# A change to a kernel

A Trainium2 kernel in Tile. Each change is traced through the code before it is run; then its result is given, and at the end why.

## The inputs

From the reference program:

~~~python
D_MODEL = 1024
BATCH = 1
SEQ = 256
DEPTH = 1
CHUNK = 64
EPS = 1e-6
ROPE_THETA = 10000.0
A_HEADS = 8
A_DK = 64
A_DV = 64
CONV_K = 4
B_HEADS = 8
B_KV_HEADS = 2
B_HD = 64
IDX_HEADS = 8
IDX_HD = 64
TOPK_MAX = 256
N_GROUPS = 4
EXPERTS_PER_GROUP = 4
N_EXPERTS = N_GROUPS * EXPERTS_PER_GROUP
TOPK_IN_GROUP = 2
D_EXPERT = 256
A_QK_W = A_HEADS * A_DK
A_V_W = A_HEADS * A_DV
B_Q_W = B_HEADS * B_HD
B_KV_W = B_KV_HEADS * B_HD
CONV_W = 2 * A_QK_W + A_V_W
IN_SPLITS = (
    ("a_q", A_QK_W), ("a_k", A_QK_W), ("a_v", A_V_W), ("a_z", A_V_W),
    ("a_beta", A_HEADS), ("a_alpha", A_HEADS),
    ("b_q", B_Q_W), ("b_k", B_KV_W), ("b_v", B_KV_W),
    ("i_q", IDX_HEADS * IDX_HD), ("i_k", IDX_HD), ("i_w", IDX_HEADS),
    ("gate_a", D_MODEL), ("gate_b", D_MODEL),
)
D_IN = sum(n for _, n in IN_SPLITS)
PLE_DIM = 256
HG_HEADS = 4
HG_DK = 128
HG_DV = 128
HG_KW = HG_HEADS * HG_DK
HG_VW = HG_HEADS * HG_DV
HG_CHUNK = 64
FOX_HEADS = 8
FOX_DH = 64
FOX_BLOCK = 128
def setup_inputs(seed=0):
    out = dict(first_inputs(seed))
    for name, value in second_inputs(seed + 1).items():
        if name != "x":
            out[name + "_2"] = value
    return out
def setup_inputs(seed=0):
    import zlib
    import numpy as np
    out = dict(_drawn_inputs(seed))
    spreads = {}
    factors = {'b_gate': 7.952,
     'a_norm_g': 3.815,
     'norm2_g': 2.89,
     'b_router_expert': 4.98,
     'norm_mix_g_2': 5.257,
     'hg_lb_logits_2': 8.0,
     'hg_onorm_g_2': 8.0,
     'fox_q_norm_g_2': 8.0,
     'fox_k_norm_g_2': 8.0,
     'norm_ffn_g_2': 15.409,
     'norm_ple_g_2': 200.0,
     'w_ple_gate_2': 23.808,
     'p_2': 8.0,
     'w_ple_proj_2': 8.0}
    for name, (base, spread) in spreads.items():
        noise = np.random.default_rng([zlib.crc32(name.encode()), seed]).standard_normal(out[name].shape)
        drawn = base * np.exp(spread * noise) if base else spread * noise
        out[name] = jnp.asarray(drawn.astype(out[name].dtype))
    for name, factor in factors.items():
        out[name] = (out[name] * factor).astype(out[name].dtype)
    return out
~~~

## The kernel

This version passes the check below. Parts that the changes do not touch are left out, as marked.

~~~python
from contextlib import ExitStack, nullcontext
import numpy as np
import concourse.bass as bass
import concourse.tile as tile
from concourse import mybir
from concourse._compat import with_exitstack
F32 = mybir.dt.float32
F32R = mybir.dt.float32r
I32 = mybir.dt.int32
BF16 = mybir.dt.bfloat16
AF = mybir.ActivationFunctionType
ALU = mybir.AluOpType
AX = mybir.AxisListType
PSUM = bass.MemoryType.PSUM
S = 256
D = 1024
EPS = 1e-6
NEG = -1e30
CAP = 64
NE = 16
DFF = 2816
RAW = 1024
NACC = 3
NSM = {"a": 3, "b": 2}
# ... lines 25 to 27 left out
    same = (p[:, None] // 64) == (p[None, :] // 64)
# ... lines 29 to 59 left out
COFF, CST = _constants()
@with_exitstack
def body(ctx, tc, I, out, dbg=None):
    nc = tc.nc
    V, A, G, T, SY = nc.vector, nc.scalar, nc.gpsimd, nc.tensor, nc.sync
    dbg = dbg or {}
    cpool = ctx.enter_context(tc.tile_pool(name="cpool", bufs=1))
    wp = ctx.enter_context(tc.tile_pool(name="wp", bufs=3))
    bp = ctx.enter_context(tc.tile_pool(name="bp", bufs=12))
    sp = ctx.enter_context(tc.tile_pool(name="sp", bufs=6))
    psa = ctx.enter_context(tc.tile_pool(name="psa", bufs=2, space=PSUM))
    pss = ctx.enter_context(tc.tile_pool(name="pss", bufs=2, space=PSUM))
    cnt = [0]
    def nm(s):
        cnt[0] += 1
        return f"{s}{cnt[0]}"
# ... lines 76 to 80 left out
    def b4(shape, dt=F32, n="b"):
        return bp.tile(shape, dt, tag="b4", name=nm(n), bufs=12)
    def a4(shape, dt=F32, n="a"):
        return bp.tile(shape, dt, tag="a4", name=nm(n), bufs=8)
    def sg4(shape, dt=F32, n="sg"):
        return bp.tile(shape, dt, tag="sg", name=nm(n), bufs=4)
    def cv(n="cv"):
        return sp.tile([128, S], F32, tag="cv", name=nm(n), bufs=3)
    def f2(shape, dt=F32, n="f"):
        return sp.tile(shape, dt, tag="f2", name=nm(n), bufs=2)
    def b2(shape, dt=F32, n="c"):
        return sp.tile(shape, dt, tag="b2" + st[0], name=nm(n), bufs=NB2[st[0]])
    def b1(shape, dt=F32, n="d"):
        return sp.tile(shape, dt, tag="b1" + st[0], name=nm(n), bufs=NB1[st[0]])
    def tiny(shape, dt=F32, n="t"):
        n_el = int(np.prod(shape[1:]))
        if n_el > 64:
            return sp.tile(shape, dt, tag="t128", name=nm(n), bufs=4)
        tag, bufs = ("t16", N16) if n_el <= 16 else ("t64", N64)
        return sp.tile(shape, dt, tag=tag + st[0], name=nm(n), bufs=bufs[st[0]])
    def stream(name, g):
        old, st[0] = st[0], name
        for v in g:
            if v:
                break
        st[0] = old
    def acc():
        return psa.tile([128, 512], F32, tag="acc", name=nm("acc"), bufs=NACC)
    def sm():
        return pss.tile([128, 512], F32, tag="sm" + st[0], name=nm("sm"), bufs=NSM[st[0]])
    def show(name, ap, sl=None):
        if name in dbg:
            d = dbg[name]
            SY.dma_start(d if sl is None else d[sl], ap)
    def bcast_row(ap, n, off=0):
        return bass.AP(tensor=ap.tensor, offset=ap.offset + off, ap=[[0, 128], [1, n]])
    cst = cpool.tile([128, CST.shape[1]], F32, name="cst")
    def C(k):
        o, n = COFF[k]
        return cst[:, o:o + n]
    ident = C("ident")
    def gain_row(g):
        gb = b4([128, D], n="g")
        SY.dma_start(gb, bcast_row(g, D))
        return gb
    xt = [b4([128, D], n="x") for _ in range(2)]
    arow = sp.tile([56, 128], F32, tag="t128", name=nm("arow"), bufs=4)
# ... lines 128 to 133 left out
    def rsqrt(v, shape):
        return rsqrts([v], shape)[0]
# ... lines 136 to 151 left out
        for _ in range(3):
# ... lines 153 to 161 left out
    DE = float(D * EPS)
    def row_scale(ss):
        v = tiny([128, 1])
        V.scalar_tensor_tensor(v, ss[:, 0:1], DE, ss[:, 1:2], op0=ALU.add, op1=ALU.add)
        return scale_diag(rsqrt(v, [128, 1]))
    def scale_diag(y):
        dg = sp.tile([128, 128], F32, tag="dg", name=nm("dg"), bufs=2)
        inst = V.tensor_scalar(dg, ident, y, float(D ** 0.5), op0=ALU.mult, op1=ALU.mult)
        return y, dg, inst
    def square(x, q):
        junk = sp.tile([128, 512], F32, tag="junk", name=nm("junk"), bufs=1)
        return A.activation(junk, x, AF.Square, accum_out=q)
    def half(x, gb, o, q, hf):
        c = slice(hf * 512, (hf + 1) * 512)
        square(x[:, c], q[:, hf:hf + 1])
        V.tensor_tensor(o[:, c], x[:, c], gb[:, c], op=ALU.mult)
    class HT:
        def __init__(self, nb):
            self.x = [(a4 if nb > 8 and j < 8 else b4)([128, 2, 2, S], F32R, n="hx") for j in range(nb // 2)]
        def hi(self, k, a=0, b=S):
            return self.x[k // 2][:, k % 2, 0, a:b]
        def lo(self, k, a=0, b=S):
            return self.x[k // 2][:, k % 2, 1, a:b]
        def both(self, k):
            return self.x[k // 2][:, k % 2]
        def pair(self, j, i, a=0, b=S):
            return self.x[j][:, :, i, a:b]
    def norm_in(xg, ss):
        ht = HT(8)
        for t in range(2):
            norm_t(ht, t, xg[t], ss[t])
        return ht
    def norm_t(ht, t, xg, q):
        transpose_in({t: xg}, ht=ht, dg={t: row_scale(q)[1]}, ts=(t,))
    def split_psum(ps, hi, lo, g=None):
        if g is None:
            A.activation(hi, ps, AF.Copy)
            V.tensor_tensor(lo, ps, hi.bitcast(F32), op=ALU.subtract)
        else:
            A.activation(hi, ps, AF.Copy, scale=g)
            V.scalar_tensor_tensor(lo, ps, g, hi.bitcast(F32), op0=ALU.mult, op1=ALU.subtract)
    def transpose_in(y, nb=8, ht=None, g=None, dg=None, room=None, ts=(0, 1), js=(0, 1), gk=None):
        ht = ht or HT(nb)
        for t in ts:
# ... lines 206 to 224 left out
    def wraw():
        return wp.tile([128, RAW], F32, tag="raw", name=nm("raw"), bufs=4)
    held = []
    def after(inst):
        return tc.issue_after(inst.ins) if inst is not None else nullcontext()
    def wsplit(raw, n, eng=None):
        ha, hl, eng = held.pop(0) if held else (None, None, eng)
        hi = wp.tile([128, RAW], F32R, tag="whi", name=nm("whi"), bufs=4)
        with after(ha):
            A.activation(hi[:, :n], raw[:, :n], AF.Copy)
        lo = wp.tile([128, RAW], F32R, tag="wlo", name=nm("wlo"), bufs=4)
        with after(hl):
            (eng or V).tensor_tensor(lo[:, :n], raw[:, :n], hi[:, :n].bitcast(F32), op=ALU.subtract)
        return hi, lo
    def wload(src, a, n):
        raw = wraw()
        SY.dma_start(raw[:, :a * n].rearrange("p (a n) -> p a n", a=a), src)
        hi, lo = wsplit(raw, a * n)
        return (hi[:, :a * n].rearrange("p (a n) -> p a n", a=a),
                lo[:, :a * n].rearrange("p (a n) -> p a n", a=a))
    def kchunks(K, n):
        st = RAW // n
        return [(k0, min(st, K - k0)) for k0 in range(0, K, st)]
    def tload(w, c0, n, k0, kn):
        return wload(w[k0 * 128:(k0 + kn) * 128, c0:c0 + n].rearrange("(k p) c -> p k c", p=128), kn, n)
    def tm(ht, w, c0, n, emit, stag=False, ws=None):
        K = w.shape[0] // 128
        ps = [acc(), acc()]
        ch = kchunks(K, n)
        late = ch[-4:] if stag else []
        def load(k0, kn):
            return tload(w, c0, n, k0, kn)
        def mms(t, k0, kn, wh, wl):
            a, b = t * 128, (t + 1) * 128
            for k in range(kn):
                kk = k0 + k
                T.matmul(ps[t][:, :n], ht.hi(kk, a, b), wh[:, k], start=kk == 0, stop=False)
                T.matmul(ps[t][:, :n], ht.hi(kk, a, b), wl[:, k], start=False, stop=False)
                T.matmul(ps[t][:, :n], ht.lo(kk, a, b), wh[:, k], start=False, stop=kk == K - 1)
# ... lines 264 to 276 left out
        for _ in then:
            pass
    def fm(ht, w, c0, nb, emit, gb=2, wide=False):
        K = w.shape[0] // 128
# ... lines 281 to 309 left out
        A.activation(e, a, AF.Exp, scale=-1.0)
        d = tiny(shape)
        V.tensor_scalar(d, e, 2.0, None, op0=ALU.add)
# ... lines 313 to 315 left out
        V.tensor_tensor(z, e, r, op=ALU.mult)
        z2 = tiny(shape)
        V.tensor_tensor(z2, z, z, op=ALU.mult)
# ... lines 319 to 323 left out
        V.tensor_tensor(q, q, z, op=ALU.mult)
        V.scalar_tensor_tensor(o, x, 0.0, q, op0=ALU.max, op1=ALU.add)
    def to_ht(o, g=None):
        return transpose_in(o, 4, g=g)
    def finish_mix(w, c_gate, bias, hT):
        gates = []
        for br in range(2):
            sg = [sg4([128, 4, S]) for _ in range(2)]
            for hf in range(2):
                def em(f, ps, hf=hf, br=br, sg=sg):
                    blk = hf * 4 + f
                    bb = bias[:, br * 8 + blk:br * 8 + blk + 1] if bias is not None else 0.0
                    A.activation(sg[hf][:, f], ps, AF.Tanh, bias=bb, scale=0.5)
                fm(hT, w, c_gate + br * 1024 + hf * 512, 4, em, wide=True)
            gates.append(sg)
        return gates
    def merge(gates, mg, hB, wa, wb):
        for hf in range(2):
            def em(f, ps, hf=hf):
                g = gates[1][hf][:, f]
                V.scalar_tensor_tensor(g, g, 1.0, ps, op0=ALU.add, op1=ALU.mult)
# ... lines 345 to 348 left out
        for hf in range(2):
            def em(f, ps, hf=hf):
                m = gates[0][hf][:, f]
                V.scalar_tensor_tensor(m, m, 1.0, ps, op0=ALU.add, op1=ALU.mult)
                V.tensor_tensor(m, m, gates[1][hf][:, f], op=ALU.add)
                split_psum(m, ht.hi(4 * hf + f), ht.lo(4 * hf + f))
# ... lines 355 to 359 left out
        for hf in range(2):
            def em(t, ps, hf=hf):
                c = slice(hf * 512, (hf + 1) * 512)
                V.scalar_tensor_tensor(x[t][:, c], ps, scale, x[t][:, c], op0=ALU.mult, op1=ALU.add)
                if gb is None:
                    square(x[t][:, c], ss[t][:, hf:hf + 1])
                    return done(t, ss[t]) if hf else None
                half(x[t], gb, xg[t], ss[t], hf)
                return done(t, xg[t], ss[t]) if hf else None
            tm(ht, w, hf * 512, 512, em, stag=hf == 1)
    def keep(xs):
        def done(t, xg, ss):
            xs.append((xg, ss))
        return done
    def then_norm(hts):
        def done(t, xg, ss):
            if not hts:
                hts.append(HT(8))
            dg = row_scale(ss)[1]
            yield
            yield
            for j in range(2):
                transpose_in({t: xg}, ht=hts[0], dg={t: dg}, ts=(t,), js=(j,))
                yield
        return done
    w_in = I["w_in"][0]
    dgs = []
    for t in range(2):
        q = tiny([128, 2])
        for hf in range(2):
# ... lines 390 to 393 left out
    ap = cpool.tile([128, 56], F32, name="ap")
# ... lines 395 to 409 left out
    prow = cpool.tile([44, 128], F32, name="prow")
# ... lines 411 to 419 left out
    bct = cpool.tile([128, sum(n for _, n in bcw)], F32, name="bct")
# ... lines 421 to 425 left out
    posi = cpool.tile([128, 2], I["positions"].dtype, name="posi")
    with nc.allow_non_contiguous_dma(reason="256 positions"):
        G.dma_start(posi, I["positions"][0].rearrange("(a p) -> p a", p=128))
    wr20 = cpool.tile([128, 8, 20], F32, name="wr20")
    G.dma_start(wr20[:, :, 0:4], I["w_router_group"][0].rearrange("(k p) c -> p k c", p=128))
    G.dma_start(wr20[:, :, 4:20], I["w_router_expert"][0].rearrange("(k p) c -> p k c", p=128))
    g8 = cpool.tile([128, 8], F32, name="g8")
# ... lines 433 to 436 left out
    par = cpool.tile([128, 44], F32, name="par")
    V.tensor_copy(par, parps[:, 0:44])
    V.tensor_tensor(wr20, wr20, par[:, 28:36][:, :, None].to_broadcast([128, 8, 20]), op=ALU.mult)
    hbg = cpool.tile([128, 18], F32, name="hbg")
# ... lines 441 to 456 left out
    def conv(i, dst):
        def em(f, ps):
            zc = sp.tile([128, S + 3], F32, tag="zc", name=nm("zc"), bufs=2)
            G.memset(zc[:, 0:3], 0.0)
            A.activation(zc[:, 3:], ps, AF.Copy)
            y = cv("cy")
            cw = [ap[:, j * 12 + i * 4 + f:j * 12 + i * 4 + f + 1] for j in range(4)]
            A.activation(y, ps, AF.Copy, scale=cw[3])
            for j in (2, 1, 0):
                V.scalar_tensor_tensor(y, zc[:, j:j + S], cw[j], y, op0=ALU.mult, op1=ALU.add)
            th = cv("ct")
            A.activation(th, y, AF.Tanh, scale=0.5)
            V.scalar_tensor_tensor(dst[:, f], th, 1.0, y, op0=ALU.add, op1=ALU.mult)
# ... lines 470 to 472 left out
    def hv(ap):
        return ap.rearrange("p (b q) -> p q b", q=2)
    oA, oeps = [], []
    def delta():
# ... lines 477 to 490 left out
        LT = a4([128, 2, 2, 4, 64], n="LT")
        QK = a4([128, 2, 2, 4, 64], n="QK")
        eG = a4([128, 4, S], n="eG")
        for t in range(2):
# ... lines 495 to 518 left out
            R = b2([128, 2, 4, 64], n="R")
# ... lines 520 to 565 left out
        V.tensor_tensor(kG, kT, eG, op=ALU.mult)
        V.tensor_tensor(qG, qT, eG, op=ALU.mult)
        def quads(ap, o):
            V.transpose(o, ap)
# ... lines 570 to 591 left out
        DD = a4([128, 2, 8, 64], n="DD")
        DT = a4([128, 2, 8, 64], n="DT")
        for dst, src in ((DT, Ti), (DD, Ti.rearrange("p i j -> p j i"))):
            Z = b2([128, 16, 2, 16], n="Z")
            V.tensor_tensor(Z, src[:, :, None].to_broadcast([128, 16, 2, 16]),
                            xm[:, None, :, None].to_broadcast([128, 16, 2, 16]), op=ALU.mult)
            Y = b2([128, 16, 2, 16], n="Y")
# ... lines 599 to 609 left out
        for s in (16, 32):
            for t in range(2):
                lt = LT[:, t].rearrange("p q b i -> p (q b) i")
                def prod(lh, rh):
                    ps = sm()
                    p3 = ps.rearrange("p (h i) -> p h i", h=8)
                    for h in range(8):
                        for c in range(2):
                            r = slice(c * 64, c * 64 + 64)
                            T.matmul(p3[r, h], lh[r, h], rh[r, h], start=True, stop=True)
                    return p3
                px = prod(lt, DD[:, t])
                X = b2([128, 8, 64], n="X")
# ... lines 623 to 694 left out
    def z_group(z, c0, a, b):
        def em(t, ps):
            A.activation(z[t][:, a:b], ps, AF.Copy)
        tm(hT, w_in, c0 + a, b - a, em)
# ... lines 699 to 716 left out
    PI = 3.1415925
    wr = tiny([128, 2, 32])
    def wrap(r):
        V.tensor_scalar(wr, r, PI, -2.0 * np.pi, op0=ALU.is_gt, op1=ALU.mult)
        V.tensor_tensor(r, r, wr, op=ALU.add)
        V.tensor_scalar(r, r, -PI, PI, op0=ALU.max, op1=ALU.min)
# ... lines 723 to 726 left out
    rcos = cpool.tile([128, 2, 2, 32], F32, name="rcos")
    rsin = cpool.tile([128, 2, 2, 32], F32, name="rsin")
# ... lines 729 to 732 left out
    def rope(t, z, nh):
        aa = b4([128, nh, 2, 32], n="ra")
        bb = b4([128, nh, 2, 32], n="rb")
        z4 = z.rearrange("p h (s d) -> p h s d", s=2)
        V.tensor_tensor(aa, z4, rcos[:, t][:, None].to_broadcast([128, nh, 2, 32]), op=ALU.mult)
        for s in range(2):
            G.tensor_tensor(bb[:, :, s], z4[:, :, 1 - s], rsin[:, t, s][:, None].to_broadcast([128, nh, 32]), op=ALU.mult)
        return aa, bb
    oB = []
    def dsa():
# ... lines 743 to 746 left out
        for t in range(2):
# ... lines 748 to 756 left out
            for k in range(4):
                T.transpose(p0[:, k * 128:(k + 1) * 128], io[:, 2 * k:2 * k + 2].rearrange("p a d -> p (a d)"), ident)
            T.transpose(p1[:, 0:128], io[:, 8:10].rearrange("p a d -> p (a d)"), ident)
            ts_ = slice(t * 128, (t + 1) * 128)
            A.activation(iqT[:, :, ts_], p0.rearrange("p (k t) -> p k t", k=4), AF.Copy)
# ... lines 762 to 764 left out
        for t in range(2):
# ... lines 766 to 774 left out
            for k in range(4):
                T.transpose(p0[:, k * 128:(k + 1) * 128], qo[:, k].rearrange("p a d -> p (a d)"), ident)
            T.transpose(p1[:, 0:128], ko, ident)
            ts_ = slice(t * 128, (t + 1) * 128)
            A.activation(bqT[:, :, ts_], p0.rearrange("p (k t) -> p k t", k=4), AF.Copy, scale=0.125)
# ... lines 780 to 783 left out
        for t in (1, 0):
            n = 128 * (t + 1)
            sc = sc2[:, t]
            for b in range(0, 4, 2):
                for par_ in range(2):
# ... lines 789 to 795 left out
                    for bi in range(2):
                        h = 2 * (b + bi) + par_
                        if b == 0 and bi == 0 and par_ == 0:
                            V.tensor_scalar(sc[:, :n], rl[:, bi, :n], iw[t][:, h:h + 1], None, op0=ALU.mult)
                        else:
# ... lines 801 to 813 left out
        def logits(t, b, a_):
# ... lines 815 to 820 left out
            L = b2([128, 2, S], n="L")
# ... lines 822 to 829 left out
        def values(t, b, a_, L, sums, ob):
            ns = t + 1
            pT = sm()
            for bi in range(2):
                for s in range(ns):
                    T.transpose(pT[:, (bi * ns + s) * 128:(bi * ns + s + 1) * 128], L[:, bi, s * 128:(s + 1) * 128], ident)
            pts = b2([128, 4, 128], n="pT")
            A.activation(pts.rearrange("p a t -> p (a t)")[:, :2 * ns * 128], pT[:, :2 * ns * 128], AF.Copy)
# ... lines 838 to 863 left out
    st[0] = "a"
    sz = [f2([128, 512], n="sz") for _ in range(2)]
    def em(t, ps):
        A.activation(sz[t], ps, AF.Tanh, scale=0.5)
        V.scalar_tensor_tensor(sz[t], sz[t], 1.0, ps, op0=ALU.add, op1=ALU.mult)
# ... lines 869 to 874 left out
    for t in range(2):
# ... lines 876 to 879 left out
        V.tensor_reduce(ss, sq, axis=AX.X, op=ALU.add)
# ... lines 881 to 884 left out
        on = b2([128, 512], n="on")
        V.tensor_tensor(on.rearrange("p (b q d) -> p q b d", q=2, d=64), ot,
                        sz[t].rearrange("p (b q d) -> p q b d", q=2, d=64), op=ALU.mult)
        oAn.append(on)
        show("o_a", on, slice(t * 128, (t + 1) * 128))
    hA = to_ht(oAn, hbg[:, 16:17])
    mg.append(hA)
    mT = next(mm_)
    xt = [b4([128, D], n="x") for _ in range(2)]
    for t in range(2):
        SY.dma_start(xt[t], I["x"][0, t * 128:(t + 1) * 128, :])
    su, on = [tiny([128, 128], BF16) for _ in range(2)]
    A.activation(su, C("su128"), AF.Copy)
    A.activation(on, C("ones"), AF.Copy)
    br20 = bct[:, 24:44]
    rl = tiny([128, 2, 20])
    lgs, rn = {}, {}
    hnh = [b4([128, 8, 128], F32R, n="hnh") for _ in range(2)]
    hnl = [b4([128, 8, 128], F32R, n="hnl") for _ in range(2)]
    def halves(t, hf, behind=None):
        src = xt[t].rearrange("s (p k) -> s k p", k=8)
        q = slice(64 * hf, 64 * hf + 64)
        A.activation(hnh[t][:, :, q], src[:, :, q], AF.Copy)
        with after(behind):
            V.tensor_tensor(hnl[t][:, :, q], src[:, :, q], hnh[t][:, :, q].bitcast(F32), op=ALU.subtract)
    def route_x(t, hf):
        ps = sm()
        for k in range(4):
            T.transpose(ps[:, k * 128:(k + 1) * 128], xt[t][:, (4 * hf + k) * 128:(4 * hf + k + 1) * 128], ident)
        hs = b2([128, 4, 128], n="hs")
        A.activation(hs.rearrange("p k t -> p (k t)"), ps, AF.Copy)
        return hs
    def route(t, hf, hs):
        if hf == 0:
            st[0] = "b"
            lgs[t] = sm()
            st[0] = "a"
        for k in range(4):
            T.matmul(lgs[t][:, 0:20], hs[:, k], wr20[:, 4 * hf + k], start=hf == 0 and k == 0, stop=hf == 1 and k == 3)
        if hf:
            V.scalar_tensor_tensor(rl[:, t], lgs[t][:, 0:20], rn[t], br20, op0=ALU.mult, op1=ALU.add)
    def routed(t, ss):
        v = tiny([128, 1])
        V.scalar_tensor_tensor(v, ss[:, 0:1], DE, ss[:, 1:2], op0=ALU.add, op1=ALU.add)
        rn[t] = rsqrt(v, [128, 1])
        V.tensor_scalar(rn[t], rn[t], float(D ** 0.5), None, op0=ALU.mult)
        if t == 0:
            yield
# ... lines 933 to 945 left out
        yield
    out_proj(mT, I["w_out"][0], xt, None, 0.5, routed)
    HOME = [lambda: a4([128, 4, 256], n="we"), lambda: sg4([128, 4, 256], n="we"), lambda: wt("raw"), lambda: wt("whi"),
            lambda: wt("wlo")]
    def wt(tag):
        return wp.tile([128, 4, 256], F32, tag=tag, name=nm("we"), bufs=4)
    ups, downs = {}, {}
    def load_up(ex):
        ups[ex] = {}
        for h in range(2):
            for i, w in enumerate(("w_exp_gate", "w_exp_up")):
                ups[ex][h, i] = w_ = HOME[ex % 5]()
                SY.dma_start(w_, I[w][0, ex].rearrange("(p k) f -> p k f", k=8)[:, 4 * h:4 * h + 4])
    def load_down(ex):
        downs[ex] = {}
        for k in range(2):
            for hf in range(2):
                st[0] = "ba"[k]
                downs[ex][k, hf] = w_ = b2([128, 512], n="wd")
                st[0] = "a"
                SY.dma_start(w_, I["w_exp_down"][0, ex].rearrange("(p k) c -> p k c", k=2)[:, k, hf * 512:(hf + 1) * 512])
    load_up(0)
    load_up(1)
# ... lines 969 to 984 left out
    V.tensor_reduce(rank, ahead[:, 0].rearrange("p (t g) i j -> p t (g i) j", t=2), axis=AX.X, op=ALU.add)
    goh = tiny([128, 2, 4])
    V.tensor_scalar(goh, rank[:, :, 0:4], 0.0, None, op0=ALU.is_equal)
    def ge(x):
        return x.rearrange("p (g e) -> p g e", e=4)
    gob = [goh[:, t, :, None].to_broadcast([128, 4, 4]) for t in range(2)]
    both = cpool.tile([128, 2, 16], BF16, name="both")
    for t in range(2):
        V.scalar_tensor_tensor(ge(both[:, t]), ge(rank[:, t, 4:20]), 2.0, gob[t], op0=ALU.is_lt, op1=ALU.mult)
    pp = sm()
    T.matmul(pp[:, 32:48], on, both[:, 0], start=True, stop=False)
    T.matmul(pp[:, 32:48], on, both[:, 1], start=False, stop=True)
    for t in range(2):
        T.matmul(pp[:, t * 16:(t + 1) * 16], su, both[:, t], start=True, stop=t == 0)
        if t:
            T.matmul(pp[:, 16:32], on, both[:, 0], start=False, stop=True)
    maxi = cpool.tile([128, 1], I32, name="maxi")
    V.tensor_reduce(maxi, pp[:, 32:48], axis=AX.X, op=ALU.max)
    psel = cpool.tile([128, 2, 16], F32, name="psel")
    V.scalar_tensor_tensor(psel, pp[:, 0:32].rearrange("p (t e) -> p t e", t=2), 1.0, both, op0=ALU.add, op1=ALU.mult)
    chosen = V.scalar_tensor_tensor(psel, psel, float(CAP), psel, op0=ALU.is_le, op1=ALU.mult)
    dgs = [sp.tile([128, 128], F32, tag="dg", name=nm("dg"), bufs=2) for _ in range(2)]
    wk = tiny([128, 2, 2, 16])
    w2_ = tiny([128, 4, 2])
    comb = cpool.tile([128, 2, 8, 3], F32, name="comb")
    def ce(t=None):
        return comb[:, :, :, 0:2] if t is None else comb[:, t, :, 0:2]
    def pairs(x):
        return x.rearrange("p t (r e) -> p t r e", e=2)
    def weigh():
        gl, m, s_, gs_, g_ = rl[:, :, 0:4], w2_[:, 0], w2_[:, 1], w2_[:, 2], w2_[:, 3]
        a, x = wk[:, 0], wk[:, 1]
        V.tensor_reduce(m, gl, axis=AX.X, op=ALU.max)
        V.tensor_tensor(x[:, :, 0:4], gl, m[:, :, None].to_broadcast([128, 2, 4]), op=ALU.subtract)
        A.activation(x[:, :, 0:4], x[:, :, 0:4], AF.Exp)
        V.tensor_reduce(gs_, x[:, :, 0:4], axis=AX.X, op=ALU.add)
        V.tensor_scalar(a, both, 1.0, 1e30, op0=ALU.subtract, op1=ALU.mult)
        V.tensor_tensor(x, rl[:, :, 4:20], both, op=ALU.mult)
        V.tensor_tensor(x, x, a, op=ALU.add)
        V.tensor_reduce(m, x, axis=AX.X, op=ALU.max)
        V.tensor_tensor(x, x, m[:, :, None].to_broadcast([128, 2, 16]), op=ALU.subtract)
        A.activation(x, x, AF.Exp)
        V.tensor_reduce(s_, x, axis=AX.X, op=ALU.add)
        V.tensor_tensor(g_, gs_, s_, op=ALU.mult)
        V.reciprocal(g_, g_)
        V.tensor_tensor(ce(), pairs(x), g_[:, :, None, None].to_broadcast([128, 2, 8, 2]), op=ALU.mult)
    xgs, ohs = {}, {}
    def gather(g):
        oh = b4([128, 2, 4, 64], F32R, n="oh")
        for t in range(2):
            last = V.tensor_tensor(oh[:, t], C("iota1")[:, None].to_broadcast([128, 4, 64]),
                                   psel[:, t, 4 * g:4 * g + 4][:, :, None].to_broadcast([128, 4, 64]), op=ALU.is_equal)
        if g == 0:
            halves(1, 1, last)
        xg = [a4([128, 4, 256], n="xg") for _ in range(2)]
        for j in range(4):
            ps = sm()
            for k in range(2):
                for i, (src, t) in enumerate(((hnh, 0), (hnl, 0), (hnh, 1), (hnl, 1))):
                    T.matmul(ps[:, k * 256:(k + 1) * 256], src[t][:, 2 * j + k], oh[:, t], start=i == 0, stop=i == 3)
            dst = xg[j // 2][:, 2 * (j % 2):2 * (j % 2) + 2]
            V.tensor_tensor(dst, ps.rearrange("p (k s) -> p k s", k=2),
                            g8[:, 2 * j:2 * j + 2, None].to_broadcast([128, 2, 256]), op=ALU.mult)
        xgs[g] = xg
        ohs[g] = oh
    gather(0)
    for t in range(2):
        V.tensor_copy(comb[:, t, :, 2], rn[t].to_broadcast([128, 8]))
    most = nc.values_load(maxi[0:1, 0:1], min_val=0, max_val=S)
    with tc.If(most > CAP):
        weigh()
        for t in range(2):
            V.tensor_scalar(dgs[t], ident, rn[t], None, op0=ALU.mult)
            V.scalar_tensor_tensor(ce(t), psel[:, t].rearrange("p (r e) -> p r e", e=2), 0.5, ce(t), op0=ALU.is_lt, op1=ALU.mult)
        def zcv(n):
            return sp.tile([128, S], F32, tag="zc", name=nm(n), bufs=2)
        for ex in range(NE):
            hh = []
            for w in ("w_exp_gate", "w_exp_up"):
                pf = [acc(), acc()]
                for j in range(4):
                    raw = f2([128, 2, 256], n="fraw")
                    SY.dma_start(raw, I[w][0, ex].rearrange("(p k) f -> p k f", k=8)[:, 2 * j:2 * j + 2])
                    for k in range(2):
                        ps = sm()
                        for t in range(2):
                            for i, src in enumerate((hnh, hnl)):
                                T.matmul(ps[:, t * 128:(t + 1) * 128], src[t][:, 2 * j + k].bitcast(F32), dgs[t],
                                         start=i == 0, stop=i == 1)
                        hx = zcv("hx")
                        V.tensor_scalar(hx, ps[:, 0:S], g8[:, 2 * j + k:2 * j + k + 1], None, op0=ALU.mult)
                        for f in range(2):
                            T.matmul(pf[f][:, :S], raw[:, k, f * 128:(f + 1) * 128], hx,
                                     start=j == 0 and k == 0, stop=j == 3 and k == 1)
                hh.append(pf)
            ax = [cv("ax") for _ in range(2)]
            for f in range(2):
                A.activation(ax[f], hh[0][f][:, :S], AF.Silu)
                V.tensor_tensor(ax[f], ax[f], hh[1][f][:, :S], op=ALU.mult)
            for hf in range(2):
                c = slice(hf * 512, (hf + 1) * 512)
                rd = []
                for f in range(2):
                    raw = f2([128, 512], n="fraw")
                    SY.dma_start(raw, I["w_exp_down"][0, ex, f * 128:(f + 1) * 128, c])
                    rd.append(raw)
                for t in range(2):
                    py = acc()
                    for f in range(2):
                        T.matmul(py, ax[f][:, t * 128:(t + 1) * 128], rd[f], start=f == 0, stop=f == 1)
                    V.scalar_tensor_tensor(xt[t][:, c], py, comb[:, t, ex // 2, ex % 2:ex % 2 + 1], xt[t][:, c], op0=ALU.mult, op1=ALU.add)
    def places(pr):
        ps = sm()
        of = ohs[pr // 2][:, :, 2 * (pr % 2):2 * (pr % 2) + 2].rearrange("p t e s -> p t (e s)").bitcast(F32)
        for t in range(2):
            T.transpose(ps[:, t * 128:(t + 1) * 128], of[:, t], ident)
        for t in range(2):
            T.matmul(ps[:, 256:259], of[:, t], comb[:, t, pr], start=t == 0, stop=t == 1)
        so = cvr()
        V.tensor_copy(so, ps[:, 0:256])
        ws, rp = tiny([128, 1]), tiny([128, 1])
        for q in range(2):
            V.tensor_copy(ws[64 * q:64 * q + 64], ps[64 * q:64 * q + 64, 256 + q:257 + q])
        V.tensor_copy(rp, ps[:, 258:259])
        return so, ws, rp
    def cvr():
        return sp.tile([128, S], F32R, tag="cv", name=nm("so"), bufs=3)
    def up(pr):
        ph = acc()
        for k in range(8):
            for i in range(2):
                for q in range(2):
                    ex = 2 * pr + q
                    e = ex % 4
                    T.matmul(ph[64 * q:64 * q + 64, i * 256:(i + 1) * 256], xgs[pr // 2][k // 4][:, k % 4, e * 64:(e + 1) * 64],
                             ups[ex][k // 4, i][:, k % 4], start=k == 0 and i == 0, stop=k == 7, skip_group_check=True)
        return ph
    def act(ph, rp):
        sl = b1([128, 256], n="sl")
        A.activation(sl, ph[:, 0:256], AF.Silu, scale=rp)
        h = b1([128, 2, 128], n="ha")
        V.scalar_tensor_tensor(h.rearrange("s k p -> s p k"), ph[:, 256:512].rearrange("s (p k) -> s p k", k=2), rp,
                               sl.rearrange("s (p k) -> s p k", k=2), op0=ALU.mult, op1=ALU.mult)
        pa = sm()
        for k in range(2):
            T.transpose(pa[:, k * 128:(k + 1) * 128], h[:, k], ident)
        aT = b1([128, 2, 128], n="aT")
        A.activation(aT.rearrange("p k s -> p (k s)"), pa[:, 0:256], AF.Copy)
        return aT
    def down(pr, aT):
        pys = [acc(), acc()]
        for hf in range(2):
            for k in range(2):
                for q in range(2):
                    o = slice(64 * q, 64 * q + 64)
                    T.matmul(pys[hf][o], aT[:, k, o], downs[2 * pr + q][k, hf], start=k == 0, stop=k == 1)
        return pys
    def scatter(pr, pys, so, ws):
        last = pr == NE // 2 - 1
        if last:
            for t in range(2):
                for hf in range(2):
                    st[0] = "ba"[t]
                    xp[t, hf] = sm()
                    st[0] = "a"
                    T.matmul(xp[t, hf], ident, xt[t][:, hf * 512:(hf + 1) * 512], start=True, stop=False)
        yh, yl = [b4([128, 2, 512], F32R, n="y") for _ in range(2)]
        for hf in range(2):
            A.activation(yh[:, hf], pys[hf], AF.Copy, scale=ws)
            V.scalar_tensor_tensor(yl[:, hf], pys[hf], ws, yh[:, hf].bitcast(F32), op0=ALU.mult, op1=ALU.subtract)
        due.append((so, yh, yl))
        if pr % 2 == 0:
            return
        for t in range(2):
            for hf in range(2):
                c = slice(hf * 512, (hf + 1) * 512)
                po = xp[t, hf] if last else sm()
                for i in range(4):
                    d = due[i // 2]
                    T.matmul(po, d[0][:, t * 128:(t + 1) * 128], d[1 + i % 2][:, hf], start=i == 0 and not last, stop=i == 3)
                if not last:
                    V.tensor_tensor(xt[t][:, c], xt[t][:, c], po, op=ALU.add)
        due.clear()
    w2 = I["w_in_2"][0]
    xp, due = {}, []
    weigh()
    NP = NE // 2
    prev = None
    for pr in range(NP + 1):
        if pr == NP:
            zq0 = [tload(w2, 2048, 386, *c) for c in kchunks(D // 128, 386)]
        if pr < NP:
            so, ws, rp = places(pr)
            ph = up(pr)
            for ex in (2 * pr + 5, 2 * pr + 6):
                if ex < NE:
                    load_up(ex)
        if prev is not None:
            aT, pso, pws = prev
            pys = down(pr - 1, aT)
            for ex in (2 * pr + 1, 2 * pr + 2):
                if ex < NE:
                    load_down(ex)
            scatter(pr - 1, pys, pso, pws)
        if pr < NP:
            prev = act(ph, rp), so, ws
        if pr == 6:
            gf = gain_row(I["final_norm_g"])
        if pr % 2 == 0 and pr < 6:
            gather(pr // 2 + 1)
    xdr = tc.dram_tile([S, D], F32, name="xdr")
    xfs = [b4([128, D], n="xf") for _ in range(2)]
    m1 = []
    hT = HT(8)
    zq = [b4([128, 16, 64], n="zq") for _ in range(2)]
    cs = [slice(hf * 512, (hf + 1) * 512) for hf in range(2)]
    qs = [(tiny([128, 2]), tiny([128, 2])) for _ in range(2)]
    def sums(t, hf):
        c = cs[hf]
        V.tensor_tensor(xfs[t][:, c], xp[t, hf], gf[:, c], op=ALU.mult)
        square(xp[t, hf], qs[t][0][:, hf:hf + 1])
        if hf == 0:
            square(xfs[t][:, c], qs[t][1][:, 0:1])
        else:
            junk = f2([128, 512], n="junk")
            V.scalar_tensor_tensor(junk, xfs[t][:, c], 1.0, xfs[t][:, c], op0=ALU.mult, op1=ALU.mult,
                                   accum_out=qs[t][1][:, 1:2])
    def turn(t):
        q, p = qs[t]
        a, b = tiny([128, 1]), tiny([128, 1])
        V.scalar_tensor_tensor(a, q[:, 0:1], DE, q[:, 1:2], op0=ALU.add, op1=ALU.add)
        V.scalar_tensor_tensor(b, p[:, 0:1], 1.0, p[:, 1:2], op0=ALU.mult, op1=ALU.add)
        V.scalar_tensor_tensor(b, a, EPS, b, op0=ALU.mult, op1=ALU.add)
        m1.append(a)
        transpose_in({t: xfs[t]}, ht=hT, dg={t: scale_diag(rsqrt(b, [128, 1]))[1]}, ts=(t,), gk=par[:, 36:44])
    for i in range(3):
        sums(i // 2, i % 2)
# ... lines 1222 to 1224 left out
    def zq_group(j, **kw):
        def em(t, ps):
            a, b = j * 386, (j + 1) * 386
            q = zq[t].rearrange("p h d -> p (h d)")
            if b <= 1024:
                A.activation(q[:, a:b], ps, AF.Copy)
            elif a >= 1024:
                A.activation(zv[t][:, a - 1024:b - 1024], ps, AF.Copy)
            else:
                A.activation(q[:, a:1024], ps[:, :1024 - a], AF.Copy)
                A.activation(zv[t][:, 0:b - 1024], ps[:, 1024 - a:], AF.Copy)
        tm(hT, w2, 2048 + j * 386, 386, em, **kw)
# ... lines 1237 to 1241 left out
    V.tensor_tensor(mx, l0, l1, op=ALU.max)
    e0 = tiny([128, 4])
    e1 = tiny([128, 4])
    V.tensor_tensor(e0, l0, mx, op=ALU.subtract)
    V.tensor_tensor(e1, l1, mx, op=ALU.subtract)
    A.activation(e0, e0, AF.Exp)
    A.activation(e1, e1, AF.Exp)
    V.tensor_tensor(e1, e1, e0, op=ALU.add)
    V.reciprocal(e1, e1)
    V.tensor_tensor(e0, e0, e1, op=ALU.mult)
# ... lines 1252 to 1254 left out
    V.tensor_tensor(lb2, e0, lb1, op=ALU.add)
# ... lines 1256 to 1262 left out
    def em(f, ps):
        th = cv("fth")
        A.activation(th, ps, AF.Tanh, scale=0.5)
        V.tensor_scalar(fg[:, f], th, lb1[:, f:f + 1], lb2[:, f:f + 1], op0=ALU.mult, op1=ALU.add)
        V.tensor_scalar(kT[:, f], th, nlb1[:, f:f + 1], olb2[:, f:f + 1], op0=ALU.mult, op1=ALU.add)
    fm(hT, w2, 512, 4, em)
    for t, y in enumerate(rsqrts(m1, [128, 1])):
        G.tensor_scalar(xfs[t], xfs[t], y, float(D ** 0.5), op0=ALU.mult, op1=ALU.mult)
        show("x3", xfs[t], slice(t * 128, (t + 1) * 128))
        SY.dma_start(xdr[t * 128:(t + 1) * 128, :], xfs[t])
    def em(f, ps):
        th = cv("qth")
        A.activation(th, ps, AF.Tanh, scale=0.5)
        V.scalar_tensor_tensor(qT[:, f], th, 1.0, ps, op0=ALU.add, op1=ALU.mult)
    fm(hT, w2, 0, 4, em)
    oF, oH = [], []
    def hgrn():
# ... lines 1280 to 1307 left out
        SF = b2([128, 4, 128], n="SF")
        ps = sm()
# ... lines 1310 to 1312 left out
        ST = [b2([128, 4, 128], n="ST") for _ in range(2)]
        for t in range(2):
            ps = sm()
            for h in range(4):
                T.matmul(ps[:, h * 128:(h + 1) * 128], kT[:, h, t * 128:(t + 1) * 128], qT[:, h, t * 128:(t + 1) * 128], start=True, stop=True)
            V.tensor_tensor(ST[t], ps.rearrange("p (h t) -> p h t", h=4), ident[:, None].to_broadcast([128, 4, 128]), op=ALU.mult)
        yield
        W = a4([128, 4, S], n="W")
# ... lines 1321 to 1334 left out
        for s in (32, 16, 8, 4, 2, 1):
# ... lines 1336 to 1342 left out
            W = a4([128, 4, S], n="W")
# ... lines 1344 to 1355 left out
        for t in range(2):
            po = sm()
            for h in range(4):
                hs = slice(h * 128, (h + 1) * 128)
                T.matmul(po[:, hs], ST[t][:, h], hv_[t][:, hs], start=True, stop=t == 0)
                if t:
                    T.matmul(po[:, hs], SF[:, h], hv_[0][:, hs], start=False, stop=True)
            sq = b2([128, 4, 128], n="hsq")
            A.activation(sq.rearrange("p h d -> p (h d)"), po, AF.Square)
# ... lines 1365 to 1369 left out
            V.tensor_tensor(oh_, po.rearrange("p (h d) -> p h d", d=128), r[:, :, None].to_broadcast([128, 4, 128]), op=ALU.mult)
            oH.append(oh_)
            yield
    hl = hgrn()
# ... lines 1374 to 1378 left out
    def em(t, ps):
        A.activation(hv_[t], ps, AF.Copy)
    tm(hT, w2, 1024, 512, em)
    def fox():
# ... lines 1383 to 1390 left out
        for t in range(2):
            T.matmul(pc_[:, t * 8:(t + 1) * 8], C("u128"), sf[:, t], start=True, stop=t == 0)
            if t:
                T.matmul(pc_[:, 8:16], C("ones"), sf[:, 0], start=False, stop=True)
        cc = tiny([128, 2, 8])
        V.tensor_copy(cc, pc_[:, 0:16].rearrange("p (t h) -> p t h", t=2))
        pct = sm()
        for t in range(2):
            T.transpose(pct[0:8, t * 128:(t + 1) * 128], cc[:, t], ident)
        cT = b1([8, S], n="cT")
        V.tensor_copy(cT, pct[0:8, :S])
        cdr = tc.dram_tile([8, S], F32, name="cdr")
        SY.dma_start(cdr, cT)
        cr = [b4([128, 4, S], n="cr") for _ in range(2)]
        for i in range(2):
            SY.dma_start(cr[i].rearrange("p h s -> p (h s)"), bcast_row(cdr, 4 * S, off=i * 4 * S))
        c0 = b4([128, 8, 128], n="c0")
        for i in range(2):
# ... lines 1409 to 1415 left out
        for t in range(2):
# ... lines 1417 to 1426 left out
            for dst, j, gain in ((fqT, 0, gq), (fkT, 1, par[:, 25:26])):
                ps = sm()
                for k in range(4):
                    T.transpose(ps[:, k * 128:(k + 1) * 128], z2[:, (4 * j + k) * 128:(4 * j + k + 1) * 128], ident)
                A.activation(dst[:, :, ts_], ps.rearrange("p (k t) -> p k t", k=4), AF.Copy, scale=gain)
            yield
        def logits(t, b, a_):
# ... lines 1434 to 1439 left out
            L = b2([128, 2, S], n="L")
# ... lines 1441 to 1491 left out
    def em(t, ps):
        A.activation(hg[t], ps, AF.Tanh, scale=0.5)
        V.scalar_tensor_tensor(hg[t], hg[t], 1.0, ps, op0=ALU.add, op1=ALU.mult)
# ... lines 1495 to 1519 left out
    for hf in range(2):
        def em(t, ps, hf=hf):
            A.activation(pp_[t][:, hf * 512:(hf + 1) * 512], ps, AF.Copy, scale=0.5)
# ... lines 1523 to 1530 left out
        def em(f, ps):
            A.activation(gs[:, f], ps, AF.Silu)
        fm(hT, wg, g * 512, nb, em, wide=True)
        def em(f, ps):
            V.tensor_tensor(ac[:, f], gs[:, f], ps, op=ALU.mult)
# ... lines 1536 to 1543 left out
    for hf in range(2):
        def em(t, ps, hf=hf):
            c = slice(hf * 512, (hf + 1) * 512)
            th = b2([128, 512], n="th")
            A.activation(th, ps, AF.Tanh, scale=0.5)
            V.scalar_tensor_tensor(th, th, 1.0, pp_[t][:, c], op0=ALU.add, op1=ALU.mult)
            V.tensor_tensor(x2[t][:, c], x2[t][:, c], th, op=ALU.add)
            SY.dma_start(out[0, t * 128:(t + 1) * 128, c], x2[t][:, c])
        tm(hP, I["w_ple_gate_2"][0], hf * 512, 512, em, stag=True)
_INS = ['x', 'positions', 'norm1_g', 'w_in', 'b_gate', 'conv_w', 'a_log', 'dt_bias', 'a_norm_g', 'w_proj_a', 'w_proj_b',
# ... lines 1554 to 1557 left out
def kernel(**inputs):
# ... lines 1559 to 1561 left out
    arrays, I = {}, {}
    for name in _INS:
        a = np.ascontiguousarray(inputs[name])
        arrays[f"in_{name}"] = a
        I[name] = nc.dram_tensor(f"in_{name}", a.shape, mybir.dt.from_np(a.dtype), kind="ExternalInput").ap()
    arrays["in_cst"] = CST
    I["cst"] = nc.dram_tensor("in_cst", CST.shape, F32, kind="ExternalInput").ap()
    out = nc.dram_tensor("out_0", (1, S, D), F32, kind="ExternalOutput").ap()
# ... lines 1570 to 1574 left out
~~~

## The check

Each version is built for the chip and then run in the instruction-level simulator with its race detector on. The run must end, and the outputs must be finite and agree with the reference within bounds. A version can fail by a data race, a semaphore race, a deadlock, NaN or inf, wrong values, a read of memory that it has not written, or a refusal by the build. The simulator fills memory that was never written with NaN and refuses most reads of bytes that still belong to an earlier tile. Tile gives a tile its slot at its first write; tiles of one tag take their slots in the order in which the code first writes them, while other ready work may be reordered; a deadlock over slots is found when the kernel is built. The race detector takes semaphore waits and drains, with what follows from them, as order. Queue order serves between TensorE's matmuls and transposes, except in the row-tile case below; on another engine it does not order a compute instruction's write after an earlier compute instruction's read, whatever the distance. It also counts as data races, when nothing orders them, two engines on one PSUM bank and 32-partition quadrant, reads included; two matmuls from different row tiles of one tiling mode into one bank and quadrant; and two Pool instructions in which different Q7 cores both read or both write the same 16 partitions, the cores being counted from each operand's start partition. A wait on an engine's compute instruction covers its earlier compute instructions. Most reads of SBUF or PSUM bytes last written under another tensor's name are refused, padding included.

## Change 1, to the kernel above

~~~diff
--- before.py
+++ after.py
@@ -1003,7 +1003,6 @@
     psel = cpool.tile([128, 2, 16], F32, name="psel")
     V.scalar_tensor_tensor(psel, pp[:, 0:32].rearrange("p (t e) -> p t e", t=2), 1.0, both, op0=ALU.add, op1=ALU.mult)
     chosen = V.scalar_tensor_tensor(psel, psel, float(CAP), psel, op0=ALU.is_le, op1=ALU.mult)
-    dgs = [sp.tile([128, 128], F32, tag="dg", name=nm("dg"), bufs=2) for _ in range(2)]
     wk = tiny([128, 2, 2, 16])
     w2_ = tiny([128, 4, 2])
     comb = cpool.tile([128, 2, 8, 3], F32, name="comb")
@@ -1051,48 +1050,6 @@
     for t in range(2):
         V.tensor_copy(comb[:, t, :, 2], rn[t].to_broadcast([128, 8]))
     most = nc.values_load(maxi[0:1, 0:1], min_val=0, max_val=S)
-    with tc.If(most > CAP):
-        weigh()
-        for t in range(2):
-            V.tensor_scalar(dgs[t], ident, rn[t], None, op0=ALU.mult)
-            V.scalar_tensor_tensor(ce(t), psel[:, t].rearrange("p (r e) -> p r e", e=2), 0.5, ce(t), op0=ALU.is_lt, op1=ALU.mult)
-        def zcv(n):
-            return sp.tile([128, S], F32, tag="zc", name=nm(n), bufs=2)
-        for ex in range(NE):
-            hh = []
-            for w in ("w_exp_gate", "w_exp_up"):
-                pf = [acc(), acc()]
-                for j in range(4):
-                    raw = f2([128, 2, 256], n="fraw")
-                    SY.dma_start(raw, I[w][0, ex].rearrange("(p k) f -> p k f", k=8)[:, 2 * j:2 * j + 2])
-                    for k in range(2):
-                        ps = sm()
-                        for t in range(2):
-                            for i, src in enumerate((hnh, hnl)):
-                                T.matmul(ps[:, t * 128:(t + 1) * 128], src[t][:, 2 * j + k].bitcast(F32), dgs[t],
-                                         start=i == 0, stop=i == 1)
-                        hx = zcv("hx")
-                        V.tensor_scalar(hx, ps[:, 0:S], g8[:, 2 * j + k:2 * j + k + 1], None, op0=ALU.mult)
-                        for f in range(2):
-                            T.matmul(pf[f][:, :S], raw[:, k, f * 128:(f + 1) * 128], hx,
-                                     start=j == 0 and k == 0, stop=j == 3 and k == 1)
-                hh.append(pf)
-            ax = [cv("ax") for _ in range(2)]
-            for f in range(2):
-                A.activation(ax[f], hh[0][f][:, :S], AF.Silu)
-                V.tensor_tensor(ax[f], ax[f], hh[1][f][:, :S], op=ALU.mult)
-            for hf in range(2):
-                c = slice(hf * 512, (hf + 1) * 512)
-                rd = []
-                for f in range(2):
-                    raw = f2([128, 512], n="fraw")
-                    SY.dma_start(raw, I["w_exp_down"][0, ex, f * 128:(f + 1) * 128, c])
-                    rd.append(raw)
-                for t in range(2):
-                    py = acc()
-                    for f in range(2):
-                        T.matmul(py, ax[f][:, t * 128:(t + 1) * 128], rd[f], start=f == 0, stop=f == 1)
-                    V.scalar_tensor_tensor(xt[t][:, c], py, comb[:, t, ex // 2, ex % 2:ex % 2 + 1], xt[t][:, c], op0=ALU.mult, op1=ALU.add)
     def places(pr):
         ps = sm()
         of = ohs[pr // 2][:, :, 2 * (pr % 2):2 * (pr % 2) + 2].rearrange("p t e s -> p t (e s)").bitcast(F32)
@@ -1192,6 +1149,56 @@
             gf = gain_row(I["final_norm_g"])
         if pr % 2 == 0 and pr < 6:
             gather(pr // 2 + 1)
+    with tc.If(most > CAP):
+        dgs = [sp.tile([128, 128], F32, tag="dg", name=nm("dg"), bufs=2) for _ in range(2)]
+        for t in range(2):
+            V.memset(xt[t], 0.0)
+            V.tensor_scalar(dgs[t], ident, rn[t], None, op0=ALU.mult)
+            V.scalar_tensor_tensor(ce(t), psel[:, t].rearrange("p (r e) -> p r e", e=2), 0.5, ce(t), op0=ALU.is_lt, op1=ALU.mult)
+        def zcv(n):
+            return sp.tile([128, S], F32, tag="zc", name=nm(n), bufs=2)
+        cw = [tiny([128, 2, 16]) for _ in range(2)]
+        V.tensor_copy(pairs(cw[0]), ce())
+        with tc.For_i(0, NE, 1) as ex:
+            hh = []
+            for w in ("w_exp_gate", "w_exp_up"):
+                pf = [acc(), acc()]
+                for j in range(4):
+                    raw = f2([128, 2, 256], n="fraw")
+                    SY.dma_start(raw, I[w][0, bass.ds(ex, 1)].rearrange("a (p k) f -> p (a k) f", k=8)[:, 2 * j:2 * j + 2])
+                    for k in range(2):
+                        ps = sm()
+                        for t in range(2):
+                            for i, src in enumerate((hnh, hnl)):
+                                T.matmul(ps[:, t * 128:(t + 1) * 128], src[t][:, 2 * j + k].bitcast(F32), dgs[t],
+                                         start=i == 0, stop=i == 1)
+                        hx = zcv("hx")
+                        V.tensor_scalar(hx, ps[:, 0:S], g8[:, 2 * j + k:2 * j + k + 1], None, op0=ALU.mult)
+                        for f in range(2):
+                            T.matmul(pf[f][:, :S], raw[:, k, f * 128:(f + 1) * 128], hx,
+                                     start=j == 0 and k == 0, stop=j == 3 and k == 1)
+                hh.append(pf)
+            ax = [cv("ax") for _ in range(2)]
+            for f in range(2):
+                A.activation(ax[f], hh[0][f][:, :S], AF.Silu)
+                V.tensor_tensor(ax[f], ax[f], hh[1][f][:, :S], op=ALU.mult)
+            for hf in range(2):
+                c = slice(hf * 512, (hf + 1) * 512)
+                rd = []
+                for f in range(2):
+                    raw = f2([128, 512], n="fraw")
+                    SY.dma_start(raw, I["w_exp_down"][0, bass.ds(ex, 1), f * 128:(f + 1) * 128, c].rearrange("a p c -> p (a c)"))
+                    rd.append(raw)
+                for t in range(2):
+                    py = acc()
+                    for f in range(2):
+                        T.matmul(py, ax[f][:, t * 128:(t + 1) * 128], rd[f], start=f == 0, stop=f == 1)
+                    V.scalar_tensor_tensor(xt[t][:, c], py, cw[0][:, t, 0:1], xt[t][:, c], op0=ALU.mult, op1=ALU.add)
+            V.tensor_copy(cw[1][:, :, 0:NE - 1], cw[0][:, :, 1:])
+            V.tensor_copy(cw[0][:, :, 0:NE - 1], cw[1][:, :, 0:NE - 1])
+        for t in range(2):
+            for hf in range(2):
+                T.matmul(xp[t, hf], ident, xt[t][:, hf * 512:(hf + 1) * 512], start=False, stop=True, skip_group_check=True)
     xdr = tc.dram_tile([S, D], F32, name="xdr")
     xfs = [b4([128, D], n="xf") for _ in range(2)]
     m1 = []
~~~

### Trace

1. The diff, hunk by hunk.
- Hunk 1 removes the two `dgs` tiles (tag `dg`, 2 slots) ahead of `weigh`.
- Hunk 2 removes the early `tc.If(most > CAP)` with its inner `weigh()` and 16 unrolled experts. `most` is still loaded here.
- Hunk 3 adds the If after the `pr` loop. It has `dgs` inside, `V.memset(xt[t], 0.0)`, two `cw` tiles `[128, 2, 16]` (tag `t64a`), a `tc.For_i` over `ex` with `bass.ds` DMAs, two shifting copies, and four `start=False` matmuls into `xp`. The last reads of `hnh`, `hnl`, `rn`, `xt`, `psel` and `comb` move here.

2. Removed block. Its waits were Tile's dependencies on `comb`, `xt`, `rn`, `hnh` and `hnl`. Does `places(0)` still find `comb` written? The outer `weigh()` before the loop writes `ce()`, and `V.tensor_copy(comb[:, t, :, 2], rn[t]...)` writes column 2. All three columns have a writer. `xt` reaches `scatter` without the overflow term, which step 7 follows.

3. PSUM banks. `NACC = 3` plus `NSM` 3 and 2 gives 8 banks.
- `scatter(7)` takes `xp[t, hf] = sm()` under `st[0] = "ba"[t]`. `xp[0, *]` holds both `smb` slots and `xp[1, *]` holds two of three `sma` slots, until `sums` after the If.
- `ps = sm()` in the If uses `sma`. Is the third slot free? Its last user is `pa` in `act` at pr=7, read out by `A.activation(aT...)`. With `last` true, `po = xp[t, hf]` takes no new tile. One slot is free.
- Trip j=0, k=0: four matmuls write `ps`, and `V.tensor_scalar(hx, ps[:, 0:S], ...)` is the only reader. It needs a `zc` slot (2, none held) and no second `sma` tile. Then k=1 takes the same slot, and so on to j=3, k=1 of `w_exp_up`, the 16th tile. The single slot serialises these tiles but forms no cycle.

4. `acc`: four `pf` tiles against 3 slots. `pys` of pair 7 is freed by the `yh`/`yl` reads. Gate takes slots 0 and 1, and up f=0 takes slot 2. Up f=1 waits for a release. `A.activation(ax[0], hh[0][0]..., AF.Silu)` depends only on the finished gate sum and a `cv` slot. The last `so` tiles were read by the `scatter(7)` matmuls, so `cv` is empty. That activation is ready work that may be reordered, and it frees slot 0. `py` comes after the multiplies have freed both up tiles. `f2`: `rd` holds 2 of 2, both read by the `py` matmuls, which need no third.

5. `b4`, 12 slots. `hnh` and `hnl` (4) used to end at `gather(3)` (pr=4), and `xt` (2) at the seeding matmuls. All six now last to the If.
- pr=5: 6, plus `oh` of groups 2 and 3, plus y pair 4 = 10.
- pr=6: `places(5)` has freed `oh` 2. 6 + `oh` 3 + pairs 4 and 5 (4 tiles) = 11. `gf` makes 12, and the `scatter(5)` matmuls do not need it.
- pr=7: pairs 4 and 5 are freed, and `places(7)` frees `oh` 3. 6 + `gf` + pair 6 = 9.
- pr=8: pair 7 brings 11.
- `xfs`, `hT` and `zq` are first written after the If, when the six are released.
The printed tiles fit. Lines 933 to 945 and 969 to 984 are left out.

6. `t16a`. `rn[0]` and `rn[1]` now span the loop. At `places(pr)` the live set is both `rn`, `ws` of pr-1 (read in the later `scatter`), and the new `ws` and `rp`: 5. The earlier `rp` went with `act`. `N16` is left out, but the printed lines bound it. `sums(0,0)`, `sums(0,1)` and `sums(1,0)` write four `qs` tiles, and `turn` writes `a` while reading `q`. That is five live tiles under the printed `st[0] = "a"`, so five slots are available. `t64a`: `wk` and `rl` end with `weigh`, leaving `cw[0]` and `cw[1]`; `N64` is left out, and `weigh` already holds two tiles of that size together.

7. Values when the If is taken.
- `V.memset(xt[t], 0.0)` writes what the seeding matmul `T.matmul(xp[t, hf], ident, xt[t]..., start=True)` read. This is a write after a read on one tile, which Tile tracks. The residual already sits in `xp`.
- The mask `psel < 0.5` times `ce(t)` comes after the last `places` read of `comb`. `psel` is 0 for unchosen experts, whose weight is exp(-1e30) = 0. It is also 0 for positions above 64, so only overflowed tokens keep a weight.
- `V.tensor_copy(pairs(cw[0]), ce())` has `[128, 2, 8, 2]` on both sides and writes all 16 columns, with column 2r+e = expert 2r+e.
- ex=0 reads column 0, expert 0. The copies move columns 1..15 to `cw[1]` 0..14 and back. ex=7 reads original column 7, and ex=15 reads original column 15. `cw[1]` column 15 is never written and never read: the second copy reads `0:NE - 1`. Source and destination are different tiles, so no operand overlaps.

8. The closing matmuls. Do they add or overwrite? The Trainium skill, PSUM — Partial Sum Buffer, states that the last-matmul flag changes nothing, that bits stay set until a first-flag matmul covers that bank and quadrant, and that a flagless matmul adds where the bit is set. The seeding matmul set all 512 columns on 128 partitions. Every `start=True` inside the If targets `ps`, `pf` or `py`, which are other live tiles and so other banks. The matmuls add `ident.T @ xt`. `skip_group_check=True` covers the reopened group. `ident` and `xt` are both F32 in SBUF, with 512 fp32 output columns, one bank. Their neighbours on TensorE are full 128-row matmuls, so no row tiles meet.

9. Dynamic DMAs. `I[w][0, bass.ds(ex, 1)]` is `[1, 1024, 256]`. The pattern gives `[128, 8, 256]`, and the slice gives `[128, 2, 256]`, matching `raw`. The down slice `[1, 128, 512]` becomes `[128, 512]`. With ex in 0..15 against 16 experts, both stay in bounds. They are plain F32 copies on the sync queue, without a cast. The Trainium skill does not say how a loop nested in an If is built, or how `cw[1]` is placed when made outside the loop and first written inside it.

10. If not taken. `xp` holds the residual plus all slotted experts, `sums` reads it, and `cw` and `dgs` have no reader outside the If.

11. Weighing. No printed line yields a certain fault. The possible ones, ranked by when they are met, are a refusal over the nested loop, then a slot shortage from unprinted tiles in `b4` or `t16a`. Both rest on unseen matter. The riskiest new access is the `start=False` matmul into `xp` after its group stopped. It is closed by the seeding line `T.matmul(xp[t, hf], ident, xt[t][:, ...], start=True, stop=False)`, whose bits no later matmul clears. The version is expected to pass.

Verdict before the run: it passes the check (chance of passing: 73 in 100).

### Result

The version deadlocked.

~~~text
DeadlockException: Deadlock detected!
Tile sm981_4538 (needed by I-4522, BassTileLoopBlock from kernel.py::1162) is waiting for a slot of tag 'sma' of pool 'pss' (bufs=3); only 2 of that tag's slots are held (by sm970_4484, sm971_4486), but this control-flow block can't start until as many are free as its body uses.
If the tiles on a line above must be live at the same time, raise bufs= for their tag or give some of them another tag.
  line 1577, in kernel: with tile.TileContext(nc) as tc:
~~~

## Trying a fix

The message says the loop block cannot start: its body uses more `sma` slots than are free, and `sm970_4484` and `sm971_4486` hold 2 of 3. Those two are `xp[1, 0]` and `xp[1, 1]`, taken in `scatter` under `st[0] = "ba"[t]` and read only by the closing matmuls and `sums`, after the loop. The body calls `ps = sm()` at 2 x 4 x 2 places, so 16 short tiles spread over the tag's slots. Step 3 let them take turns in the third slot, but by the message the block can't start until as many are free as its body uses. Moving the block behind `scatter` with `tc.For_i` set this off. A repair must cut the body's demand to one slot. `pss` and `psa` already fill all 8 banks, so `bufs` cannot grow; one `ps` per trip suffices.

~~~diff
--- before.py
+++ after.py
@@ -1161,4 +1161,5 @@
         V.tensor_copy(pairs(cw[0]), ce())
         with tc.For_i(0, NE, 1) as ex:
+            ps = sm()
             hh = []
             for w in ("w_exp_gate", "w_exp_up"):
@@ -1168,5 +1169,4 @@
                     SY.dma_start(raw, I[w][0, bass.ds(ex, 1)].rearrange("a (p k) f -> p (a k) f", k=8)[:, 2 * j:2 * j + 2])
                     for k in range(2):
-                        ps = sm()
                         for t in range(2):
                             for i, src in enumerate((hnh, hnl)):
~~~

The body now asks for one `sma` slot and one is free. Each rewrite of `ps` waits for the preceding `hx` read, and each half starts with `start=True`, so values stay the same. The four `pf` tiles still rely on the first Silu freeing one of three `acc` slots, as they did before the change. The remaining risks are a fault hidden behind this build stop, in the nested loop, the dynamic DMAs or the reopened `xp` groups. They weigh less than the closed fault. Chance of passing: 77 in 100.

The patched version passed the check.

The run confirms that one `ps` per trip lets the block start; the patched version was not run on a chip. The patch cures the fault for the check. Each `ps` fill waits for the preceding `hx` read, as the one free `sma` slot would have required anyway. The try's "must cut the body's demand to one slot" is too narrow: taking `ps` from another tag with room, as the message suggests, would cut the demand on `sma` to none. The cause says `xp` is "read only by the closing matmuls and `sums`"; the matmuls write it, and `sums` reads it.

## Why change 1 failed

The deciding rule comes from the message: a control-flow block whose body uses none of the tiles that hold a tag's slots starts only when as many slots of that tag are free as its body uses. It asks for no more than the tag's slots: the passing body makes 4 + 4 = 8 `acc` tiles and starts with three slots. In the kernel before the change, the same `ps` line stood in a `range(NE)` loop ahead of any `xp` tile.

On a chip. The build stops while the instructions are being ordered, so no program exists and nothing reaches a chip.

The trace in hindsight. Step 3 found the two held `sma` slots and the one free slot, then closed with "The single slot serialises these tiles but forms no cycle." It assumed that tiles inside `tc.For_i` need only one free slot, taken in turn, as in unrolled code. The diff shows two changes here: `range(NE)` became `tc.For_i`, and the block moved behind the `xp` tiles. The runs do not show whether the move alone would have failed. Step 11's "No printed line yields a certain fault" falls with step 3.

Step 9 admitted that the building of the nested loop was unknown but never carried that doubt back to step 3. Step 4 did not apply the entry rule to `acc` either, but its finding that `pys` of pair 7 is freed meets it: no `acc` slot is held at entry.

The other faults in step 11 are absent: the patched version keeps the nested loop and the same `b4` and `t16a` tiles. No message shows whether the branch was taken, so steps 7 and 8 stay unconfirmed.

To carry over. When code is put into a control-flow block, as when an unrolled loop becomes `tc.For_i`, or when such a block moves, list for each tag used in its body the tiles that stay live across the block. Where the body uses none of them, as with the two `xp` tiles here, check the free slots at entry against the slots of that tag that the body uses, since one free slot reused in turn by many tiles was not enough here; a tag with all its slots free at entry is safe from this rule, however many tiles the body makes.
